# A change to a kernel

A Trainium2 kernel in raw Bass. Each change is traced through the code before it is run; then its result is given, and at the end why.

## The inputs

From the reference program:

~~~python
D_MODEL = 1024
BATCH = 1
SEQ = 128
DEPTH = 2
DEC_BATCH = 1
DEC_SEQ = 2048
PAST_LEN = 128
GRID_W = 64
D_MIX = D_MODEL
BRANCH_W = D_MIX // 4
Q_BLOCK = 128
ROPE_THETA = 10000.0
EPS = 1e-6
MLA_V = 64
MLA_HEADS = BRANCH_W // MLA_V
MLA_NOPE = 64
MLA_ROPE = 32
MLA_QK = MLA_NOPE + MLA_ROPE
MLA_Q_RANK = 192
MLA_KV_RANK = 128
MLA_W = MLA_HEADS * MLA_V
SSD_P = 64
SSD_HEADS = BRANCH_W // SSD_P
SSD_W = SSD_HEADS * SSD_P
SSD_GROUPS = 2
SSD_N = 64
SSD_CONV = 3
SSD_CHUNK = 128
SSD_CONV_CH = SSD_W + 2 * SSD_GROUPS * SSD_N
CF_W = BRANCH_W
CF_K = 31
GQA_HD = 64
GQA_HEADS = BRANCH_W // GQA_HD
GQA_KV_HEADS = 2
GQA_W = GQA_HEADS * GQA_HD
SPLITS = (MLA_Q_RANK, MLA_KV_RANK, MLA_ROPE, MLA_W,
          SSD_CONV_CH, 2 * SSD_HEADS, SSD_W,
          CF_W, CF_W, CF_W,
          GQA_W, GQA_KV_HEADS * GQA_HD, GQA_KV_HEADS * GQA_HD, GQA_W)
IN_W = sum(SPLITS)
kernel_name = 'hybrid_diffusion_mla_ssd_conformer_gqa'
~~~

The reference program's inputs, by name, type and shape:

~~~text
x_prompt: float32 [1, 128, 1024]
x_sample: float32 [1, 2048, 1024]
cache_mla_ckv: float32 [1, 2, 128, 128]
cache_mla_krope: float32 [1, 2, 128, 32]
cache_gqa_k: float32 [1, 2, 128, 2, 64]
cache_gqa_v: float32 [1, 2, 128, 2, 64]
state_ssd: float32 [1, 2, 2, 4, 64, 64]
c: float32 [1, 1024]
c_ctx: float32 [1024]
w_mod: float32 [2, 1024, 3072]
b_mod: float32 [2, 3072]
norm_g: float32 [2, 1024]
w_in: float32 [2, 1024, 2920]
w_out: float32 [2, 1024, 1024]
mla_q_norm_g: float32 [2, 192]
mla_w_uq: float32 [2, 192, 384]
mla_kv_norm_g: float32 [2, 128]
mla_w_ukv: float32 [2, 128, 512]
mla_q_head_g: float32 [2, 96]
mla_k_head_g: float32 [2, 96]
ssd_conv_w: float32 [2, 3, 512]
ssd_conv_b: float32 [2, 512]
ssd_dt_bias: float32 [2, 2, 4]
ssd_a_log: float32 [2, 2, 4]
ssd_d: float32 [2, 4]
ssd_norm_g: float32 [2, 256]
cf_conv_w: float32 [2, 31, 256]
cf_conv_b: float32 [2, 256]
cf_ln_g: float32 [2, 256]
cf_ln_b: float32 [2, 256]
gqa_q_g: float32 [2, 64]
gqa_k_g: float32 [2, 64]
~~~

## The kernel

This version passes the check below. Parts that the changes do not touch are left out, as marked.

~~~python
from contextlib import ExitStack
import numpy as np
import concourse.bass as bass
from concourse import mybir
F32 = mybir.dt.float32
F32R = mybir.dt.float32r
I32 = mybir.dt.int32
ALU = mybir.AluOpType
ACT = mybir.ActivationFunctionType
AX = mybir.AxisListType
P = 128
D = 1024
DC = D // P
DEPTH = 2
LAT = 2048
NLAT = LAT // P
NT = NLAT + 1
# ... lines 18 to 30 left out
KEYS = (NLAT + 1) * P
NMLA = 4
PART_LOADS = ((32, 80), (32, 16))
KW = 31
# ... lines 35 to 50 left out
START = 1
# ... lines 52 to 87 left out
class Banks:
    def __init__(self, nc, x, size):
        self.banks = [[x.enter_context(nc.semaphore(f"bank{b}_{i}")) for i in range(size[b])] for b in range(2)]
# ... lines 91 to 96 left out
    def name(self):
        self.named[self.turn] += 1
        return self.banks[self.turn][self.named[self.turn] - 1]
    def set_back(self, pool, both=False):
        for b in range(2):
            if both or b != self.turn:
                for sem in self.banks[b][:self.named[b]]:
                    pool.sem_clear(sem)
                    pool.sem_inc(sem, START)
class Scope:
    def __init__(self, nc, x, tag, banks=None):
        self.nc, self.x, self.tag, self.sems, self.banks = nc, x, tag, [], banks and banks.take()
    def sb(self, name, shape, dt=F32):
        return self.x.enter_context(self.nc.sbuf_tensor(f"{self.tag}_{name}", shape, dt))
    def ps(self, name, shape):
        return self.x.enter_context(self.nc.psum_tensor(f"{self.tag}_{name}", shape, F32))
    def sem(self, name):
        if self.banks:
            return self.banks.name()
# ... lines 116 to 122 left out
    def block(self):
        if not self.banks:
# ... lines 125 to 145 left out
def modulation_phase(nc, A, K, S, W):
    RING, NB = 4, 6
    with ExitStack() as x:
# ... lines 149 to 161 left out
        small, cond, tanhed, silued, rowed, turned, kept, spread, gated, dch = (
            s.sem(n) for n in ("small", "cond", "tanhed", "silued", "rowed", "turned", "kept", "spread", "gated", "dch"))
# ... lines 164 to 171 left out
        def _(sp):
            def load(i):
                sp.dma_start(w[i % RING][:, :], A["w_mod"][i // DC, (i % DC) * P:(i % DC + 1) * P, :]).then_inc(loaded[i % RING], 16)
            with nc.allow_non_contiguous_dma(reason="small vectors, channels on partitions"):
                sp.dma_start(cc[:, 0, :], A["c"][0].rearrange("(c p) -> p c", p=P)).then_inc(cond, 16)
                sp.dma_start(cc[:, 1, :], A["c_ctx"].rearrange("(c p) -> p c", p=P)).then_inc(cond, 16)
                for i in range(RING):
                    load(i)
# ... lines 180 to 184 left out
            for i in range(RING, DEPTH * DC):
                sp.wait_ge(used, i - RING + 1 + START)
                load(i)
            sp.wait_ge(zeroed, 1 + START)
            W.load_first(sp, A, 0)
            with nc.allow_non_contiguous_dma(reason="narrow zero columns"):
                for a, e in ((0, KW // 2), (KW // 2 + LAT, KW // 2 + YC_CTX), (KW // 2 + YC_CTX + P, S.GR.shape[-1])):
# ... lines 192 to 199 left out
        def _(pool):
            pool.memset(zeros[:, :], 0.0).then_inc(zeroed, 1)
            K.banks.set_back(pool, both=True)
        @block.tensor
        def _(pe):
            def turn(l):
# ... lines 206 to 212 left out
                mm.then_inc(turned, 1)
# ... lines 214 to 243 left out
        def _(dve):
# ... lines 245 to 251 left out
            for l in range(DEPTH):
# ... lines 253 to 259 left out
                dve.wait_ge(turned, l + 1 + START)
# ... lines 261 to 268 left out
                emit(ins, kept, dve, l + 1)
def halves(ap, b):
    q = ap.shape[-1] // 4
    return ap.rearrange("p h (a b q) -> p h a b q", a=2, b=2, q=q)[:, :, :, b, :]
HB = D // 2
GROUP = 2 * P
NGRP = LAT // GROUP
XC_CTX, YC_CTX = LAT + 1, LAT + KW // 2
CHANNELS = ((C_GL, 256), (C_V, 256), (B_XBC, 512))
GATES = ((A_G, 256), (B_Z, 256), (C_G, 256), (D_G, 256))
HEADS = ((A_Q, A_G - A_Q), (B_DT, NDT), (D_Q, D_G - D_Q))
def load_weight_rows(sp, A, l, parts, c, raw, loaded):
    at = 0
    for first, width in parts:
        sp.dma_start(raw[:, at:at + width], A["w_in"][l][c * P:(c + 1) * P, first:first + width]).then_inc(loaded, 16)
        at += width
class InputWeights:
    def __init__(self, nc, x, K, l):
        self.s = Scope(nc, x, f"w_in{l}")
        self.raw = [self.s.sb(f"raw{i}", [P, D]) for i in range(4)]
        self.loaded = K.w_loaded.sems[4 * l:4 * l + 4]
    def load_first(self, sp, A, l):
# ... lines 291 to 296 stand in the diff
class FirstHead:
    def __init__(self, nc, x, l):
        s = Scope(nc, x, f"first{l}")
        self.K1 = s.sb("K1", [P, KEYS], F32R)
        self.Q1 = s.sb("Q1", [P, LAT], F32R)
class OutputAhead:
    def __init__(self, nc, x, l, spare):
        s = Scope(nc, x, f"ahead{l}")
        self.hi, self.lo = s.sb("hi", [P, DC, D], F32R), s.sb("lo", [P, DC, D], F32R)
        self.ng, self.lg, self.lb = (s.sb(n, [P, 256]) for n in ("ng", "lg", "lb"))
        self.raw = [spare[1], spare[3]]
        self.G = [t[:, :] for t in self.raw]
        self.O = [t[:, 0:768] for t in (spare[0], spare[2])]
        self.C = [t[:, 768:D].rearrange("p (f t) -> p f t", f=2) for t in (spare[0], spare[2])]
def h_loads(sweep, n):
    return sweep * ((NT + 1) // 2 if n % 2 == 0 else NT // 2) + n // 2 + 1
def split_high(act, hi, raw, c, width, done):
    act.activation(hi[:, c, 0:width], raw[:, 0:width], ACT.Copy).then_inc(done, 1)
def split_low(dve, hi, lo, raw, c, width, done):
    dve.tensor_tensor(lo[:, c, 0:width], raw[:, 0:width], hi[:, c, 0:width].bitcast(F32), ALU.subtract).then_inc(done, 1)
def channels_phase(nc, A, K, S, l, xin, W):
    hi, lo, hi_next, lo_next = W.hi[0], W.lo[0], W.hi[1], W.lo[1]
    with ExitStack() as x:
# ... lines 320 to 326 stand in the diff
        TG = s.sb("TG", [P, 2, GROUP])
        pss, pv, pr, ptmp = (s.sb(n, [P, 1]) for n in ("pss", "pv", "pr", "ptmp"))
        cw = s.sb("cw", [P, 4, 3])
        cb = s.sb("cb", [P, 4])
# ... lines 331 to 337 stand in the diff
        md = [K.mod[:, l, 1 if m == CTX else 0, :] for m in range(NT)]
        def subs(g):
            return range(2 * g, min(2 * g + 2, NT))
        def width(g):
            return GROUP if g < NGRP else P + 2
        @block.sync
        def _(sp):
            def load_x(m):
                if m >= 2:
                    sp.wait_ge(q["turned"], m - 1 + START)
                sp.dma_start(xt[m % 2][:, :], xin[m * P:(m + 1) * P, :]).then_inc(q[f"x_loaded{m % 2}"], 16)
            load_x(0)
            load_x(1)
            with nc.allow_non_contiguous_dma(reason="taps, channels on partitions"):
                for f in range(4):
                    sp.dma_start(cw[:, f, :], A["ssd_conv_w"][l][:, f * P:(f + 1) * P].rearrange("k p -> p k")).then_inc(q["taps"], 16)
                sp.dma_start(cb[:, :], A["ssd_conv_b"][l].rearrange("(f p) -> p f", p=P)).then_inc(q["taps"], 16)
            def store_h(m):
                sp.wait_ge(q["lo_ready"], m + 1 + START)
                g, u = divmod(m, 2)
                for part, t in enumerate((hh, hl)):
                    sp.dma_start(S.HT[m, :, part, :], t[g % 2][:, u, :, :].rearrange("p c t -> p (c t)").bitcast(F32)).then_inc(q[f"h_stored{g % 2}"], 16)
            def prepared(g):
                for m in subs(g):
                    if m + 2 < NT:
                        load_x(m + 2)
                    store_h(m)
            load_x(2)
            for c in range(4, DC):
                sp.wait_ge(q["w_lo"], c - 3 + START)
                load_weight_rows(sp, A, l, CHANNELS, c, W.raw[c - 4], q[f"rest_loaded{c - 4}"])
                if c == 5:
                    load_x(3)
            for m in range(2):
                store_h(m)
            def store_x(g):
                sp.wait_ge(q["xc_ready"], g + 1 + START)
                sp.dma_start(S.XC[:, :, g * GROUP:g * GROUP + width(g)].rearrange("f p t -> p f t"),
                             XY[:, :, 0:width(g)]).then_inc(q["xc_stored"], 16)
            def load_next(c):
# ... lines 378 to 383 stand in the diff
                if g == 0:
                    sp.wait_ge(q["w_lo"], DC + START)
                if g < 4:
                    load_next(2 * g)
                    load_next(2 * g + 1)
                n = len(subs(g)) * P
                at = g * GROUP if g < NGRP else YC_CTX
                sp.wait_ge(q["g_ready"], g + 1 + START)
                sp.dma_start(S.GR[:, :, KW // 2 + at:KW // 2 + at + n].rearrange("f p t -> p f t"), TG[:, :, 0:n]).then_inc(q["g_stored"], 16)
# ... lines 393 to 398 stand in the diff
            sp.wait_ge(q["xc_stored"], 16 * (NGRP + 1) + START)
        @block.gpsimd
# ... lines 401 to 406 stand in the diff
                pe.wait_ge(q["xn_ready"], m + 1 + START)
                if m:
                    pe.wait_ge(q["hf_steps"], DC * m + START)
                for c in range(DC):
                    mm = pe.transpose(pT[:, c * P:(c + 1) * P], xt[m % 2][:, c * P:(c + 1) * P], K.ident[:, :])
                mm.then_inc(q["turned"], 1)
            def free(k):
                if k < 6:
                    return
                g, i = divmod(k - 6, 4)
                name, value = (("tanh_ready", g + 1), ("g_ready", g + 1), ("xb_ready", 2 * g + 1), ("xb_ready", 2 * g + 2))[i]
                pe.wait_ge(q[name], value + START)
            turn(0)
            turn(1)
            for g in range(NGRP + 1):
                n = len(subs(g))
                pe.wait_ge(q["lo_ready"], 2 * g + n + START)
                if g < NGRP:
                    turn(2 * g + 2)
                for i in range(4):
                    k = 4 * g + i
                    free(k)
                    out = bank[k % 6]
                    for f in range(2):
                        cols = slice((2 * i + f) * P, (2 * i + f + 1) * P)
                        for c in range(DC):
                            if g == 0 and i == 0 and f == 0:
                                pe.wait_ge(q["w_lo"], c + 1 + START)
                            H, L = hh[g % 2][:, 0:n, c, :], hl[g % 2][:, 0:n, c, :]
# ... lines 436 to 439 left out
                    mm.then_inc(q[("gl_done", "v_done", "xb_done", "xb_done")[i]], 1)
# ... lines 441 to 443 left out
        def _(act):
            def square(m):
                act.wait_ge(q[f"x_loaded{m % 2}"], 16 * (m // 2 + 1) + START)
                if m >= 2:
                    act.wait_ge(q["lo_ready"], m - 1 + START)
# ... lines 449 to 455 left out
            def evac(m):
                g, u = divmod(m, 2)
                act.wait_ge(q["turned"], m + 1 + START)
                if u == 0 and g >= 2:
                    act.wait_ge(q["xb_done"], 2 * g - 2 + START)
                    act.wait_ge(q[f"h_stored{g % 2}"], 64 * (g // 2) + START)
                if m >= 2:
                    act.wait_ge(q["lo_ready"], m - 1 + START)
                for c in range(DC):
                    act.activation(hf[m % 2][:, c * P:(c + 1) * P], pT[:, c * P:(c + 1) * P], ACT.Identity,
                                   scale=md[m][:, c:c + 1], bias=md[m][:, DC + c:DC + c + 1]).then_inc(q["hf_steps"], 1)
                act.wait_ge(q["hf_steps"], DC * (m + 1) + START)
                act.activation(hh[g % 2][:, u, :, :].rearrange("p c t -> p (c t)"), hf[m % 2][:, :], ACT.Copy).then_inc(q["hi_ready"], 1)
            def glu(g):
                n = len(subs(g)) * P
                act.wait_ge(q["gl_done"], g + 1 + START)
                act.wait_ge(q["g_stored"], 16 * g + START)
                act.activation(TG[:, :, 0:n], bank[4 * g % 6][:, :, 0:n], ACT.Tanh, scale=0.5).then_inc(q["tanh_ready"], 1)
            def history(g):
                old = XB[(g - 1) % 2]
                act.wait_ge(q["xb_ready"], 2 * g + START)
# ... lines 477 to 479 left out
            def evac_x(g, j):
                n = len(subs(g)) * P
                at = 2 if g < NGRP else 3
                act.wait_ge(q["xb_done"], 2 * g + j + 1 + START)
                if g >= 2 and j == 0:
                    act.wait_ge(q["xy_ready"], g - 1 + START)
                act.activation(XB[g % 2][:, 2 * j:2 * j + 2, at:at + n], bank[(4 * g + 2 + j) % 6][:, :, 0:n], ACT.Copy).then_inc(q["xb_ready"], 1)
# ... lines 487 to 495 left out
            for c in range(DC):
                act.wait_ge(W.loaded[c] if c < 4 else q[f"rest_loaded{c - 4}"], 16 * len(CHANNELS) + START)
                split_high(act, hi, W.raw[c % 4], c, D, q["w_hi"])
# ... lines 499 to 502 left out
            for g in range(NGRP + 1):
                first = 2 * g + 2
                if g < NGRP:
# ... lines 506 to 514 left out
                if 1 <= g <= 4:
                    for c in (2 * g - 2, 2 * g - 1):
                        act.wait_ge(q[f"next_loaded{c % 2}"], 16 * len(GATES) * (c // 2 + 1) + START)
                        split_high(act, hi_next, W.raw[c % 2], c, D, q["next_hi"])
                if g < NGRP and first + 1 < NT:
# ... lines 520 to 526 left out
            silu(NGRP)
        @block.vector
        def _(dve):
# ... lines 530 to 545 left out
            def low(m):
                g, u = divmod(m, 2)
                dve.wait_ge(q["hi_ready"], m + 1 + START)
                flat = [t[g % 2][:, u, :, :].rearrange("p c t -> p (c t)") for t in (hl, hh)]
                dve.tensor_tensor(flat[0], hf[m % 2][:, :], flat[1].bitcast(F32), ALU.subtract).then_inc(q["lo_ready"], 1)
            def glu(g):
                n = len(subs(g)) * P
                dve.wait_ge(q["tanh_ready"], g + 1 + START)
                dve.wait_ge(q["v_done"], g + 1 + START)
                dve.scalar_tensor_tensor(TG[:, :, 0:n], TG[:, :, 0:n], 1.0, bank[(4 * g + 1) % 6][:, :, 0:n],
                                         ALU.add, ALU.mult).then_inc(q["g_ready"], 1)
            def conv_x(g):
                X, w_ = XB[g % 2], width(g)
                dve.wait_ge(q["xb_ready"], 2 * g + 2 + START)
                dve.wait_ge(q["hist_ready" if g else "padded"], max(g, 1) + START)
                if g == NGRP:
# ... lines 562 to 587 left out
            dve.wait_ge(q["taps"], 16 * 5 + START)
            setup(dve.tensor_scalar(cw[:, :, :], cw[:, :, :], 0.5, None, ALU.mult))
            setup(dve.tensor_scalar(cb[:, :], cb[:, :], 0.5, None, ALU.mult))
            for c in range(DC):
                dve.wait_ge(q["w_hi"], c + 1 + START)
                split_low(dve, hi, lo, W.raw[c % 4], c, D, q["w_lo"])
# ... lines 594 to 596 left out
            for g in range(NGRP + 1):
                first = 2 * g + 2
                if g < NGRP:
                    if first + 1 < NT:
                        rms_scale(first + 1)
                    low(first)
                if g:
                    conv_x(g - 1)
                glu(g)
                if 1 <= g <= 4:
                    for c in (2 * g - 2, 2 * g - 1):
                        dve.wait_ge(q["next_hi"], c + 1 + START)
                        split_low(dve, hi_next, lo_next, W.raw[c % 2], c, D, q["next_lo"])
                if g:
                    conv_silu(g - 1)
                if g < NGRP and first + 1 < NT:
                    if first + 2 < NT:
                        rms_scale(first + 2)
                    low(first + 1)
            conv_x(NGRP)
            conv_silu(NGRP)
def gates_phase(nc, A, K, S, l, W):
    hi, lo, hi_next, lo_next = W.hi[1], W.lo[1], W.hi[0], W.lo[0]
    wide = sum(w for _, w in HEADS)
    ALL = YC_CTX + P
# ... lines 622 to 636 stand in the diff
        loads = lambda n: h_loads(2 * l, n)
# ... lines 638 to 647 stand in the diff
                if c >= 2:
                    sp.wait_ge(q["next_lo"], c - 1 + START)
                with nc.allow_non_contiguous_dma(reason="eight step columns"):
                    load_weight_rows(sp, A, l, HEADS, c, W.raw[c % 2], q[f"next_loaded{c % 2}"])
            load_next(0)
            load_next(1)
            def store_conv(i):
                sp.wait_ge(q["conv_ready"], i + 1 + START)
                sp.dma_start(S.YC[:, :, i * WIN:(i + 1) * WIN].rearrange("f p t -> p f t"), GY[:, :, :]).then_inc(q["conv_stored"], 16)
            for n in range(NT):
                sp.wait_ge(q["gt_ready"], 2 * n + 2 + START)
                sp.dma_start(S.G[n * P:(n + 1) * P, :], GT[n % 2][:, :]).then_inc(q[f"gt_stored{n % 2}"], 16)
                if n == NLAT // 2:
                    store_conv(0)
                if 3 <= n < 3 + DC - 2:
                    load_next(n - 1)
            store_conv(1)
            sp.wait_ge(q["gt_stored0"], 16 * (NT + 1) // 2 + START)
            sp.wait_ge(q["gt_stored1"], 16 * NLAT // 2 + START)
# ... lines 667 to 678 stand in the diff
                pe.wait_ge(ht_loaded[n % 2], 16 * loads(n))
                for h in range(2):
                    k = 2 * n + h
                    if k >= 8:
                        pe.wait_ge(q["gt_ready"], k - 7 + START)
                    cols = slice(h * HB, (h + 1) * HB)
                    for c in range(DC):
                        H, L = ht[n % 2][:, 0, c, :], ht[n % 2][:, 1, c, :]
                        pe.matmul(b[k % 8][:, :], H, hi[:, c, cols], start=(c == 0), stop=False)
                        pe.matmul(b[k % 8][:, :], H, lo[:, c, cols], start=False, stop=False)
                        mm = pe.matmul(b[k % 8][:, :], L, hi[:, c, cols], start=False, stop=(c == DC - 1))
                    mm.then_inc(q["done"], 1)
        @block.scalar
        def _(act):
            for k in range(2 * NT):
                act.wait_ge(q["done"], k + 1 + START)
                if k >= 2:
                    act.wait_ge(q["gt_ready"], k - 1 + START)
                act.activation(TH[k % 2][:, :], b[k % 8][:, :], ACT.Tanh, scale=0.5).then_inc(q["tanh_ready"], 1)
                if k % 2 and 6 <= k < 6 + 2 * DC:
                    c = (k - 6) // 2
                    act.wait_ge(q[f"next_loaded{c % 2}"], 16 * len(HEADS) * (c // 2 + 1) + START)
                    split_high(act, hi_next, W.raw[c % 2], c, wide, q["next_hi"])
        @block.vector
# ... lines 703 to 709 stand in the diff
                    dve.wait_ge(q[f"win_loaded{i}"], 16 + START)
                    dve.wait_ge(q["conv_stored"], 16 * i + START)
                for f in range(2):
                    y = GY[:, f, :]
                    if k == 0:
                        conv(dve.tensor_scalar(y, win[i][:, f, 0:WIN], fw[:, f, 0:1], fb[:, f:f + 1], ALU.mult, ALU.add))
                        continue
                    final = k == KW - 1 and f == 1
                    if final:
                        conv.settle()
                    ins = dve.scalar_tensor_tensor(y, win[i][:, f, k:k + WIN], fw[:, f, k:k + 1], y, ALU.mult, ALU.add)
                    if final:
                        ins.then_inc(q["conv_ready"], 1)
# ... lines 723 to 729 stand in the diff
                    dve.wait_ge(q["tanh_ready"], k + 1 + START)
                    if h == 0 and n >= 2:
# ... lines 732 to 738 stand in the diff
                    if k % 2 and 6 <= k < 6 + 2 * DC:
                        c = (k - 6) // 2
                        dve.wait_ge(q["next_hi"], c + 1 + START)
                        split_low(dve, hi_next, lo_next, W.raw[c % 2], c, wide, q["next_lo"])
def heads_phase(nc, A, K, S, l, W):
    hi, lo = W.hi[0], W.lo[0]
    NE = A_G + NDT
    with ExitStack() as x:
        s = Scope(nc, x, f"head{l}", K.banks)
        wuq = s.sb("wuq", [QK, 2, 4 * QK])
        wukv = s.sb("wukv", [P, 4 * P])
        gq = s.sb("gq", [P, QR])
# ... lines 751 to 757 stand in the diff
        junk = [s.sb(f"junk{i}", [P, A_G]) for i in range(2)]
        ss, v, r, tmp = (s.sb(n, [P, 16]) for n in ("ss", "v", "r", "tmp"))
        krss = [s.sb(f"krss{i}", [P, 1]) for i in range(2)]
        ql = s.sb("ql", [P, QR])
        ck = s.sb("ck", [P, KVR])
        LT = s.sb("LT", [P, 3, P])
        qsq = s.sb("qsq", [P, 4, QK])
        KV = s.sb("KV", [P, 4, P])
        ksq = s.sb("ksq", [P, 4, NOPE])
        gsq = [s.sb(f"gsq{i}", [P, 6, HD]) for i in range(2)]
        QKt = s.sb("QKt", [P, 8, QK])
        GN = s.sb("GN", [P, 6, HD])
        GR = s.sb("GR", [P, 6, HD])
        t1 = s.sb("t1", [P, 6, HD])
        t2 = s.sb("t2", [P, 6, HD])
        m1 = s.sb("m1", [P, 8, ROPE])
        m2 = s.sb("m2", [P, 8, ROPE])
        QST = s.sb("QST", [QK, 2, 4, P], F32R)
        KST = s.sb("KST", [QK, 2, 4, P], F32R)
        GST = s.sb("GST", [P, 3, 2, P], F32R)
        bE, bD, bL, bU, bK, bQ, bR, bG = (s.ps(n, [P, 512]) for n in ("bE", "bD", "bL", "bU", "bK", "bQ", "bR", "bG"))
        names = ("small gains_loaded gains rp_loaded0 rp_loaded1 t0_done t3_done s1_done s2_done s3_done s5_done "
                 "e0_ready e3_ready lt_ready sq_ready qst_ready kst_ready gst_ready qlow_ready klow_ready glow_ready "
                 "norm_steps qlck_ready q_steps qk_ready qkr_ready g_steps gn_ready gr_ready "
                 "dt_stored0 dt_stored1 v3_stored0 v3_stored1 v_stored q_stored k_stored g_stored out_stored").split()
        q = {n: s.sem(n) for n in names}
        ht_loaded = K.ht_loaded
        loads = lambda n: h_loads(2 * l + 1, n)
        block = s.block()
        @block.sync
        def _(sp):
            def load_rope(n):
                sp.dma_start(rp[n % 2][:, :], A["rope"][n * P:(n + 1) * P, :]).then_inc(q[f"rp_loaded{n % 2}"], 16)
            with nc.allow_non_contiguous_dma(reason="broadcast gains"):
                sp.dma_start(wuq[:, :, :], A["mla_w_uq"][l].rearrange("(a p) n -> p a n", a=2)).then_inc(q["small"], 16)
                sp.dma_start(wukv[:, :], A["mla_w_ukv"][l]).then_inc(q["small"], 16)
                sp.dma_start(gq[:, :], A["mla_q_norm_g"][l].partition_broadcast(P)).then_inc(q["gains_loaded"], 16)
                sp.dma_start(gkv[:, :], A["mla_kv_norm_g"][l].partition_broadcast(P)).then_inc(q["gains_loaded"], 16)
                for i, (mla, gqa) in enumerate((("mla_q_head_g", "gqa_q_g"), ("mla_k_head_g", "gqa_k_g"))):
                    sp.dma_start(qkg[:, i, :], A[mla][l].partition_broadcast(P)).then_inc(q["gains_loaded"], 16)
                    sp.dma_start(gg[:, i, :], A[gqa][l].partition_broadcast(P)).then_inc(q["gains_loaded"], 16)
            load_rope(0)
            load_rope(1)
            for n in range(NT + 2):
                if n < NT:
                    rows = slice(n * P, (n + 1) * P)
                    sp.wait_ge(q["e0_ready"], n + 1 + START)
                    sp.dma_start(S.DT[rows, :], E0[n % 2][:, A_G:NE]).then_inc(q[f"dt_stored{n % 2}"], 16)
                if 1 <= n <= NT:
                    sp.wait_ge(q["sq_ready"], n + START)
                    sp.dma_start(S.V[0:4, :, n, :].rearrange("h p d -> p h d"), KV[:, :, NOPE:P]).then_inc(q["v_stored"], 16)
                if n < NT:
                    sp.wait_ge(q["e3_ready"], n + 1 + START)
# ... lines 811 to 816 left out
                if n >= 2:
# ... lines 818 to 824 left out
                                 KST[:, :, :, :].rearrange("r s h t -> r (s h) t").bitcast(F32)).then_inc(q["k_stored"], 16)
                    sp.wait_ge(q["glow_ready"], m + 1 + START)
                    for o in range(2):
                        part = slice(o * HD, (o + 1) * HD)
                        sp.dma_start(S.QG[o, :, :, :, tok].rearrange("k s r t -> r (k s) t"),
                                     GST[part, 0:2, :, :].rearrange("r k s t -> r (k s) t").bitcast(F32)).then_inc(q["g_stored"], 16)
                        sp.dma_start(S.KG[o, :, :, key].rearrange("s r t -> r s t"),
                                     GST[part, 2, :, :].bitcast(F32)).then_inc(q["g_stored"], 16)
                if n == CTX:
                    sp.dma_start(A["new_mla_krope"][0, l], E0[n % 2][:, A_R:A_R + ROPE]).then_inc(q["out_stored"], 16)
                    sp.dma_start(A["new_gqa_v"][0, l], E3[n % 2][:, 6:8, :]).then_inc(q["out_stored"], 16)
                    sp.wait_ge(q["qlck_ready"], n + 1 + START)
                    sp.dma_start(A["new_mla_ckv"][0, l], ck[:, :]).then_inc(q["out_stored"], 16)
                if n == NT:
                    sp.wait_ge(q["gn_ready"], NT + START)
                    sp.dma_start(A["new_gqa_k"][0, l], GN[:, 4:6, :]).then_inc(q["out_stored"], 16)
            sp.wait_ge(q["dt_stored0"], 16 * (NT + 1) // 2 + START)
            sp.wait_ge(q["dt_stored1"], 16 * NLAT // 2 + START)
            sp.wait_ge(q["v3_stored0"], 32 * (NT + 1) // 2 + START)
            sp.wait_ge(q["v3_stored1"], 32 * NLAT // 2 + START)
            for name, per in (("v_stored", 16), ("q_stored", 16), ("k_stored", 16), ("g_stored", 64)):
                sp.wait_ge(q[name], per * NT + START)
# ... lines 847 to 858 stand in the diff
                for c in range(DC):
                    H, L = ht[n % 2][:, 0, c, :], ht[n % 2][:, 1, c, :]
                    pe.matmul(out, H, hi[:, c, a:e], start=(c == 0), stop=False)
                    pe.matmul(out, H, lo[:, c, a:e], start=False, stop=False)
                    mm = pe.matmul(out, L, hi[:, c, a:e], start=False, stop=(c == DC - 1))
                return mm
            for n in range(NT + 2):
                if n < NT:
                    pe.wait_ge(ht_loaded[n % 2], 16 * loads(n))
                    pe.wait_ge(q["e0_ready"], n + START)
                    project(n, bE[:, 0:NE], 0, NE).then_inc(q["t0_done"], 1)
                if 1 <= n <= NT:
                    pe.wait_ge(q["small"], 32 + START)
                    pe.wait_ge(q["lt_ready"], n + START)
                    pe.wait_ge(q["qk_ready"], n - 1 + START)
                    pe.wait_ge(q["sq_ready"], n - 1 + START)
                    for a in range(2):
                        pe.matmul(bU[:, 0:4 * QK], LT[0:QK, a, :], wuq[:, a, :], start=(a == 0), stop=(a == 1))
                    pe.matmul(bK[:, :], LT[:, 2, :], wukv[:, :], start=True, stop=True).then_inc(q["s2_done"], 1)
                if n >= 2:
                    pe.wait_ge(q["qkr_ready"], n - 1 + START)
# ... lines 880 to 889 left out
                if n < NT:
                    pe.wait_ge(q["e3_ready"], n + START)
                    project(n, bD[:, :], NE, NE + 512).then_inc(q["t3_done"], 1)
# ... lines 893 to 898 left out
        def _(act):
            def square(out, src, n, total):
                return act.activation(out, src, ACT.Square, scale=float(n) ** -0.5, accum_out=total)
            for n in range(NT + 2):
# ... lines 903 to 919 left out
                if n >= 2:
# ... lines 921 to 926 left out
                    act.wait_ge(q["g_stored"], 64 * (n - 2) + START)
                    act.activation(GST[:, :, 0, :], bG[:, 0:3 * P].rearrange("p (k t) -> p k t", k=3), ACT.Copy).then_inc(q["gst_ready"], 1)
                if n < NT:
                    act.wait_ge(q["t3_done"], n + 1 + START)
# ... lines 931 to 1018 left out
    before = [g for g in range(h % 2, h + 1, 2)]
    return l * 2 * (first + rest) + sum(first if g < NMLA else rest for g in before)
def scan_phase(nc, A, K, S, l, F, spare):
# ... lines 1022 to 1025 left out
    BACK = [CTX] + list(range(NLAT - 1, -1, -1))
    FWD = [CTX] + list(range(NLAT))
    PIECES = [(1537, NT * P + 2), (1025, 1537), (513, 1025), (1, 513)]
    with ExitStack() as x:
        s = Scope(nc, x, f"scan{l}", K.banks)
# ... lines 1031 to 1035 left out
        SB = s.sb("SB", [P, NLAT, W4])
# ... lines 1037 to 1061 left out
        names = ("small skip_loaded zeroed s_loaded z_loaded x_loaded0 x_loaded1 x_loaded2 x_loaded3 t_ready u_ready ln_ready "
                 "init_turned init_ready da_ready sums_done factors_ready weights_ready turned xt_ready xd_ready "
# ... lines 1064 to 1083 left out
        def _(sp):
            with nc.allow_non_contiguous_dma(reason="narrow rows"):
# ... lines 1086 to 1096 left out
            for i in range(1, 4):
                a, b = PIECES[i]
                sp.dma_start(X[:, :, a:b], S.XC[:, :, a:b].rearrange("f p t -> p f t")).then_inc(q[f"x_loaded{i}"], 16)
                if i == 1:
                    with nc.allow_non_contiguous_dma(reason="broadcast gain"):
# ... lines 1102 to 1132 left out
        def _(pool):
# ... lines 1134 to 1139 left out
            K.banks.set_back(pool)
# ... lines 1141 to 1144 left out
        def _(pe):
            def turn(i):
# ... lines 1147 to 1153 left out
                mm.then_inc(q["turned"], 1)
# ... lines 1155 to 1212 left out
            for i in range(NLAT):
# ... lines 1214 to 1230 left out
            pe.wait_ge(q["bs_ready"], NLAT - 1 + START)
# ... lines 1232 to 1239 left out
            pe.wait_ge(q["bs_ready"], NLAT + START)
# ... lines 1241 to 1250 left out
        def _(act):
# ... lines 1252 to 1256 left out
            def copy(i):
                act.wait_ge(q["turned"], i + 1 + START)
# ... lines 1259 to 1326 left out
        def _(dve):
# ... lines 1328 to 1347 left out
            emit(dve.tensor_copy(SB[:, NLAT - 1, :], pY[:, W4:2 * W4]), q["init_ready"], dve, 2)
# ... lines 1349 to 1357 left out
            def update(new, old, decay, made_, done):
                for h in range(4):
                    ins = dve.scalar_tensor_tensor(diagonal(new, h), diagonal(old, h), decay[h // 2 * HD:h // 2 * HD + HD, h:h + 1],
                                                   diagonal(made_, h), ALU.mult, ALU.add)
                    if h == 3:
                        ins.then_inc(done, 1)
            def first_state(new, made_, done):
# ... lines 1365 to 1367 left out
                ins.then_inc(done, 1)
# ... lines 1369 to 1388 left out
            for i in range(NLAT):
                n = BACK[i]
                if i + 1 < NLAT:
# ... lines 1392 to 1403 left out
            def weigh(k):
                n = FWD[k]
                if k == 0:
                    dve.wait_ge(q["xt_ready"], NT + START)
                    dve.wait_ge(q["bst_done"], NLAT + START)
# ... lines 1409 to 1411 left out
            def masks(k):
                dve.wait_ge(q["scores_done"], k + 1 + START)
                banks = pG[:, :].rearrange("p (g c) -> p g c", g=2)[:, :, 0:P]
                dve.tensor_tensor(G[:, :, :, :], banks.unsqueeze(1).broadcast_to([P, 2, 2, P]),
# ... lines 1416 to 1454 left out
def attention_phase(nc, A, K, S, l, F, O, spare):
    NKT = NLAT + 1
# ... lines 1457 to 1467 left out
    with ExitStack() as x:
        s = Scope(nc, x, f"attn{l}", K.banks)
# ... lines 1470 to 1492 left out
        names = ("v_loaded0 v_loaded1 zeroed ones ones_set st_done exp_done pv_done acc_done "
                 "p1_done red_done negm_ready mrow_done mrow_ready ot_copied den_done rden_ready turned o_ready "
# ... lines 1495 to 1497 left out
        def loads(h, part):
            return head_loads(l, h, part)
        @block.sync
        def _(sp):
# ... lines 1502 to 1516 left out
            with nc.allow_non_contiguous_dma(reason="broadcast gains"):
# ... lines 1518 to 1561 left out
        def _(pool):
            def load(h):
                par, (a, b) = h % 2, K.qk_loaded[h % 2]
                if is_mla(h):
                    khi, klo, qhi, qlo = S.KM[0, h], S.KM[1, h], S.QM[0, h], S.QM[1, h]
                    if h:
                        pool.dma_start(K1[par][0:QK, :], khi[:, 0:KEYS]).then_inc(a, 16)
                        pool.dma_start(Q1[par][0:QK, :], qhi[:, 0:LAT]).then_inc(a, 16)
                    pool.dma_start(K2[par][0:QK, :], klo[:, 0:KEYS]).then_inc(b, 16)
                    pool.dma_start(Q2[par][0:QK, :], qlo[:, 0:LAT]).then_inc(b, 16)
                else:
                    o, pair = h % 2, (h - NMLA) // 2
                    khi, klo, qhi, qlo = S.KG[pair, 0], S.KG[pair, 1], S.QG[o, pair, 0], S.QG[o, pair, 1]
                    keys, toks = slice(0, KEYS), slice(0, LAT)
                    for half in range(2):
                        pool.dma_start(K1[par][half * HD:(half + 1) * HD, :], khi[:, keys]).then_inc(a, 16)
                    pool.dma_start(Q1[par][0:HD, :], qhi[:, toks]).then_inc(a, 16)
                    pool.dma_start(Q2[par][HD:P, :], qhi[:, toks]).then_inc(a, 16)
                    pool.dma_start(Q1[par][HD:P, :], qlo[:, toks]).then_inc(a, 16)
                    pool.dma_start(K2[par][HD:P, :], klo[:, keys]).then_inc(b, 16)
            zero, summed, ones = Chain(pool, q["zeroed"]), Chain(pool, q["c_summed"]), Chain(pool, q["ones"])
            load(0)
# ... lines 1584 to 1586 left out
            load(1)
            K.banks.set_back(pool)
# ... lines 1589 to 1592 left out
            for h in range(2, NH):
# ... lines 1594 to 1597 left out
                load(h)
        @block.tensor
        def _(pe):
# ... lines 1601 to 1664 left out
            def turn(B):
# ... lines 1666 to 1669 left out
                mm.then_inc(q["turned"], 1)
# ... lines 1671 to 1694 left out
            pe.wait_ge(K.qk_loaded[0][0], loads(0, 0))
# ... lines 1696 to 1698 left out
            pe.wait_ge(K.qk_loaded[0][1], loads(0, 1))
            pe.wait_ge(q["ones"], 2 + START)
            for B in range(NSB):
# ... lines 1702 to 1706 left out
                if b == PER - 1 and not last:
                    for part in range(2):
                        pe.wait_ge(K.qk_loaded[(h + 1) % 2][part], loads(h + 1, part))
# ... lines 1710 to 1743 left out
        def _(act):
# ... lines 1745 to 1757 left out
            def copy_ot(B):
                act.wait_ge(q["pv_done"], (B + 1) * NKT + START)
                if B:
                    act.wait_ge(q["turned"], B + START)
                act.activation(OTs[:, :], OT[:, :], ACT.Copy).then_inc(q["ot_copied"], 1)
            def output(B, half):
                act.wait_ge(q["turned"], B + 1 + START)
# ... lines 1765 to 1875 left out
def output_phase(nc, A, K, S, l, xin, xout, ahead, W):
    with ExitStack() as x:
        s = Scope(nc, x, f"out{l}", K.banks)
# ... lines 1879 to 1899 left out
        pg_ready, lo_ready = s.sem("pg_ready"), s.sem("lo_ready")
# ... lines 1901 to 1907 left out
        def walk(eng, body):
            for n in range(2):
                body(n, n, 0, True, True)
            with eng.Fori(0, NLAT // 2 - 2) as j:
                for u in range(2):
                    body(j * 2 + (u + 2), u, j + 1, True, True)
            body(NLAT - 2, 0, NLAT // 2 - 1, True, True)
            body(NLAT - 1, 1, NLAT // 2 - 1, True, False)
            body(CTX, 0, NLAT // 2, False, False)
        @block.sync
        def _(sp):
            def load(n, par):
                rows = bass.ds(n * P, P)
                sp.dma_start(C[par][:, :, :], S.YC[:, :, bass.ds(YC_CTX if is_ctx(n) else n * P, P)].rearrange("f p t -> p f t")).then_inc(loaded[par], 16)
                sp.dma_start(O[par][:, :], S.O[rows, :]).then_inc(loaded[par], 16)
                sp.dma_start(G[par][:, :], S.G[rows, :]).then_inc(loaded[par], 16)
# ... lines 1924 to 1926 left out
            load(2, 0)
            load(3, 1)
            for k in range(2):
                sp.dma_start(gate[:, k, :], S.GATE[2 * l + k, :, :]).then_inc(gains, 16)
            def load_later(n, par):
                sp.wait_ge(og_ready, n - 1 + START)
                sp.wait_ge(pg_ready, 2 * n - 2 + START)
                load(n, par)
# ... lines 1935 to 1944 left out
            if W is not None:
                W.load_first(sp, A, l + 1)
            with sp.Fori(0, NLAT // 2 - 3) as j:
                for u in range(2):
                    body(j * 2 + (u + 2), u, True, True)
            body(NLAT - 4, 0, True, True)
            body(CTX - 3, 1, True, True)
            body(NLAT - 2, 0, False, True)
            body(NLAT - 1, 1, False, True)
            body(CTX, 0, False, False)
            sp.wait_ge(stored[0], 16 * (NT + 1) // 2 + START)
            sp.wait_ge(stored[1], 16 * NLAT // 2 + START)
        @block.tensor
        def _(pe):
            def turn_conv(n, par, cnt):
                pe.wait_ge(loaded[par], cnt * 48 + START)
                pe.wait_ge(lo_ready, (0 if isinstance(n, int) and n < 2 else n - 1) + START)
# ... lines 1962 to 1970 left out
            def body(n, par, cnt, turn_next=True, conv_next=True):
                pe.wait_ge(lo_ready, n + 1 + START)
# ... lines 1973 to 1989 left out
            with pe.Fori(0, NLAT // 2 - 2) as j:
                for u in range(2):
                    body(j * 2 + (u + 2), u, j + 1)
            body(NLAT - 2, 0, NLAT // 2 - 1)
            body(NLAT - 1, 1, NLAT // 2 - 1, True, False)
            body(CTX, 0, NLAT // 2, False, False)
# ... lines 1996 to 2011 left out
        def _(dve):
# ... lines 2013 to 2037 left out
            def low(n, par):
                dve.wait_ge(ot_ready, n + 1 + START)
                emit(dve.tensor_tensor(oTl[par][:, :, :].rearrange("p c t -> p (c t)"), pT[par][:, :],
                                       oTh[par][:, :, :].rearrange("p c t -> p (c t)").bitcast(F32), ALU.subtract),
                     lo_ready, dve, n + 1)
# ... lines 2043 to 2058 left out
        def _(pool):
# ... lines 2060 to 2069 left out
            def body(n, par, j, more, ahead):
                if ahead:
                    gates(n + 2, par, j + 1)
                if isinstance(n, int) and n == 1:
                    K.banks.set_back(pool)
            walk(pool, body)
INPUTS = {
# ... lines 2077 to 2084 left out
    "cf_conv_w": (DEPTH, KW, 256), "cf_conv_b": (DEPTH, 256), "cf_ln_g": (DEPTH, 256),
# ... lines 2086 to 2092 left out
class Scratch:
    def __init__(self, nc):
# ... lines 2095 to 2103 left out
        self.HT = dram("HT", NT, P, 2, DC * P)
        self.GATE = dram("GATE", 2 * DEPTH, P, D)
        self.XC = dram("XC", 4, P, NT * P + 2)
        self.GR = dram("GR", 2, P, YC_CTX + P + 1 + KW - 1)
# ... lines 2108 to 2110 left out
class Persistent:
    def __init__(self, nc, x):
        def sb(name, shape):
            return x.enter_context(nc.sbuf_tensor(name, shape, F32))
# ... lines 2115 to 2119 left out
        self.banks = Banks(nc, x, BANK)
# ... lines 2121 to 2123 left out
        self.ht_loaded = [x.enter_context(nc.semaphore(f"ht_loaded{i}")) for i in range(2)]
        self.qk_loaded = [[x.enter_context(nc.semaphore(f"qk_loaded{i}{part}")) for part in "ab"] for i in range(2)]
def build(nc, A):
    S = Scratch(nc)
    with ExitStack() as x:
        K = Persistent(nc, x)
# ... lines 2130 to 2132 left out
        W = InputWeights(nc, weights, K, 0)
        modulation_phase(nc, A, K, S, W)
        for l in range(DEPTH):
            xin = A["x"] if l == 0 else S.X1
            xout = A["y"] if l == DEPTH - 1 else S.X1
            with ExitStack() as second:
                W.add_parts(second)
                channels_phase(nc, A, K, S, l, xin, W)
                gates_phase(nc, A, K, S, l, W)
            heads_phase(nc, A, K, S, l, W)
            weights.close()
            W = InputWeights(nc, weights, K, l + 1)
            with ExitStack() as first:
                F = FirstHead(nc, first, l)
                scan_phase(nc, A, K, S, l, F, W.raw)
                with ExitStack() as ahead:
                    O = OutputAhead(nc, ahead, l, W.raw)
                    attention_phase(nc, A, K, S, l, F, O, W.raw)
                    output_phase(nc, A, K, S, l, xin, xout, O, W if l + 1 < DEPTH else None)
# ... lines 2152 to 2159 left out
    A, feeds = {}, {}
    for n, shape in INPUTS.items():
        A[n] = nc.dram_tensor(f"in_{n}", shape, F32, kind="ExternalInput").ap()
        feeds[f"in_{n}"] = np.ascontiguousarray(arrays[n])
    for n, shape in OUTPUTS.items():
        A[n] = nc.dram_tensor(f"out_{n}", shape, F32, kind="ExternalOutput").ap()
# ... lines 2166 to 2169 left out
~~~

## The check

Each version is built for the chip and then run in the instruction-level simulator with its race detector on. The run must end, and the outputs must be finite and agree with the reference within bounds. A version can fail by a data race, a semaphore race, a deadlock, NaN or inf, wrong values, a read of memory that it has not written, or a refusal by the build. The simulator fills memory that was never written with NaN and refuses most reads of bytes that still belong to an earlier tile.

## Change 1, to the kernel above

~~~diff
--- before.py
+++ after.py
@@ -291,6 +291,8 @@
         for c in range(4):
             load_weight_rows(sp, A, l, CHANNELS, c, self.raw[c], self.loaded[c])
     def add_parts(self, second):
+        self.turned = [self.s.sb(f"turned{i}", [P, 2, DC, P], F32R) for i in range(2)]
+        self.fw, self.fb = self.s.sb("fw", [P, 2, KW]), self.s.sb("fb", [P, 2])
         self.hi, self.lo = [self.s.sb("hi0", [P, DC, D], F32R)], [self.s.sb("lo0", [P, DC, D], F32R)]
         for name, parts in (("hi1", self.hi), ("lo1", self.lo)):
             parts.append(second.enter_context(self.s.nc.sbuf_tensor(f"{self.s.tag}_{name}", [P, DC, D], F32R)))
@@ -320,7 +322,7 @@
         s = Scope(nc, x, f"chan{l}", K.banks)
         xt = [s.sb(f"xt{i}", [P, D]) for i in range(2)]
         hf = [s.sb(f"hf{i}", [P, D]) for i in range(2)]
-        hh = [s.sb(f"hh{i}", [P, 2, DC, P], F32R) for i in range(2)]
+        hh = W.turned
         hl = [s.sb(f"hl{i}", [P, 2, DC, P], F32R) for i in range(2)]
         XB = [s.sb(f"XB{i}", [P, 4, 2 + GROUP]) for i in range(2)]
         XY, XH = (W.raw[i][:, :].rearrange("p (f t) -> p f t", f=4) for i in (2, 3))
@@ -331,7 +333,7 @@
         pT = s.ps("pT", [P, D])
         bank = [s.ps(f"b{i}", [P, 2, GROUP]) for i in range(6)]
         names = ("x_loaded0 x_loaded1 taps rest_loaded0 rest_loaded1 rest_loaded2 rest_loaded3 next_loaded0 next_loaded1 next_hi next_lo w_hi w_lo ss_ready rms_steps r_ready xn_ready turned "
-                 "hf_steps hi_ready lo_ready h_stored0 h_stored1 gl_done v_done xb_done tanh_ready g_ready g_stored xb_ready "
+                 "fw_loaded hf_steps hi_ready lo_ready h_stored0 h_stored1 gl_done v_done xb_done tanh_ready g_ready g_stored xb_ready "
                  "padded hist_ready setup conv_steps xy_ready xh_ready xc_ready xc_stored").split()
         q = {n: s.sem(n) for n in names}
         block = s.block()
@@ -378,6 +380,10 @@
                 if c >= 2:
                     sp.wait_ge(q["next_lo"], c - 1 + START)
                 load_weight_rows(sp, A, l, GATES, c, W.raw[c % 2], q[f"next_loaded{c % 2}"])
+            with nc.allow_non_contiguous_dma(reason="taps, channels on partitions"):
+                for f in range(2):
+                    sp.dma_start(W.fw[:, f, :], A["cf_conv_w"][l][:, f * P:(f + 1) * P].rearrange("k p -> p k")).then_inc(q["fw_loaded"], 16)
+                sp.dma_start(W.fb[:, :], A["cf_conv_b"][l].rearrange("(f p) -> p f", p=P)).then_inc(q["fw_loaded"], 16)
             for g in range(NGRP + 1):
                 if g < NGRP:
                     prepared(g + 1)
@@ -393,6 +399,7 @@
                 if g:
                     store_x(g - 1)
             store_x(NGRP)
+            sp.wait_ge(q["fw_loaded"], 48 + START)
             sp.wait_ge(q["h_stored0"], 32 * (NGRP + 1) + START)
             sp.wait_ge(q["h_stored1"], 32 * NGRP + START)
             sp.wait_ge(q["g_stored"], 16 * (NGRP + 1) + START)
@@ -401,6 +408,10 @@
         def _(pool):
             pool.memset(XB[0][:, :, 0:2], 0.0).then_inc(q["padded"], 1)
             K.banks.set_back(pool)
+            pool.wait_ge(q["xb_done"], 2 * NGRP + START)
+            pool.wait_ge(q["h_stored0"], 64 + START)
+            pool.wait_ge(q["h_stored1"], 32 * NGRP + START)
+            pool.dma_start(hh[1][:, :, :, :].rearrange("p s c t -> p s (c t)"), S.HT[0, :, :, :]).then_inc(K.ht_loaded[0], 16)
         @block.tensor
         def _(pe):
             def turn(m):
@@ -622,15 +633,14 @@
     WIN = ALL // 2 + ALL % 2
     with ExitStack() as x:
         s = Scope(nc, x, f"gate{l}", K.banks)
-        ht = [s.sb(f"ht{i}", [P, 2, DC, P], F32R) for i in range(2)]
+        ht = [W.turned[1], W.turned[0]]
         TH = [s.sb(f"TH{i}", [P, HB]) for i in range(2)]
         GT = [s.sb(f"GT{i}", [P, D]) for i in range(2)]
         win = [s.sb(f"win{i}", [P, 2, WIN + KW - 1]) for i in range(2)]
         GY = s.sb("GY", [P, 2, WIN])
-        fw = s.sb("fw", [P, 2, KW])
-        fb = s.sb("fb", [P, 2])
+        fw, fb = W.fw, W.fb
         b = [s.ps(f"b{i}", [P, HB]) for i in range(8)]
-        names = ("win_loaded0 win_loaded1 taps next_loaded0 next_loaded1 next_hi next_lo done tanh_ready gt_ready "
+        names = ("win_loaded0 win_loaded1 next_loaded0 next_loaded1 next_hi next_lo done tanh_ready gt_ready "
                  "gt_stored0 gt_stored1 setup conv_steps conv_ready conv_stored").split()
         q = {n: s.sem(n) for n in names}
         ht_loaded = K.ht_loaded
@@ -638,10 +648,6 @@
         block = s.block()
         @block.sync
         def _(sp):
-            with nc.allow_non_contiguous_dma(reason="taps, channels on partitions"):
-                for f in range(2):
-                    sp.dma_start(fw[:, f, :], A["cf_conv_w"][l][:, f * P:(f + 1) * P].rearrange("k p -> p k")).then_inc(q["taps"], 16)
-                sp.dma_start(fb[:, :], A["cf_conv_b"][l].rearrange("(f p) -> p f", p=P)).then_inc(q["taps"], 16)
             for i in range(2):
                 sp.dma_start(win[i][:, :, :], S.GR[:, :, i * WIN:i * WIN + WIN + KW - 1].rearrange("f p t -> p f t")).then_inc(q[f"win_loaded{i}"], 16)
             def load_next(c):
@@ -667,12 +673,13 @@
             sp.wait_ge(q["conv_stored"], 32 + START)
         @block.gpsimd
         def _(pool):
-            for n in range(NT):
-                if n >= 2:
-                    pool.wait_ge(q["done"], 2 * (n - 1) + START)
-                pool.dma_start(ht[n % 2][:, :, :, :].rearrange("p s c t -> p s (c t)"), S.HT[n, :, :, :]).then_inc(ht_loaded[n % 2], 16)
-                if n == 1:
-                    K.banks.set_back(pool)
+            def load(tile, m):
+                pool.dma_start(tile[:, :, :, :].rearrange("p s c t -> p s (c t)"), S.HT[m, :, :, :]).then_inc(ht_loaded[m % 2], 16)
+            load(ht[1], 1)
+            K.banks.set_back(pool)
+            for n in range(2, NT + 2):
+                pool.wait_ge(q["done"], 2 * (n - 1) + START)
+                load(ht[n % 2], n % NT)
         @block.tensor
         def _(pe):
             for n in range(NT):
@@ -703,7 +710,6 @@
         def _(dve):
             setup = Chain(dve, q["setup"])
             conv = Lagged(dve, q["conv_steps"])
-            dve.wait_ge(q["taps"], 16 * 3 + START)
             setup(dve.tensor_scalar(fw[:, :, :], fw[:, :, :], 0.5, None, ALU.mult))
             def tap(i, k):
                 if k == 0:
@@ -723,7 +729,9 @@
                     else:
                         conv(ins)
             taps = [(i, k) for i in range(2) for k in range(KW)]
-            done = 0
+            done = 2
+            for i, t in taps[:done]:
+                tap(i, t)
             for n in range(NT):
                 for h in range(2):
                     k = 2 * n + h
@@ -732,7 +740,7 @@
                         dve.wait_ge(q[f"gt_stored{n % 2}"], 16 * (n // 2) + START)
                     dve.scalar_tensor_tensor(GT[n % 2][:, h * HB:(h + 1) * HB], TH[k % 2][:, :], 1.0, b[k % 8][:, :],
                                              ALU.add, ALU.mult).then_inc(q["gt_ready"], 1)
-                    upto = len(taps) * (k + 1) // (2 * NT)
+                    upto = min(len(taps), 2 + len(taps) * (k + 1) // (2 * NT - 1))
                     for i, t in taps[done:upto]:
                         tap(i, t)
                     done = upto
@@ -751,7 +759,7 @@
         gkv = s.sb("gkv", [P, KVR])
         qkg = s.sb("qkg", [P, 2, QK])
         gg = s.sb("gg", [P, 2, HD])
-        ht = [s.sb(f"ht{i}", [P, 2, DC, P], F32R) for i in range(2)]
+        ht = W.turned
         rp = [s.sb(f"rp{i}", [P, RT]) for i in range(2)]
         E0 = [s.sb(f"E0{i}", [P, NE]) for i in range(2)]
         E3 = [s.sb(f"E3{i}", [P, 8, HD]) for i in range(2)]
@@ -847,12 +855,10 @@
             sp.wait_ge(q["out_stored"], 64 + START)
         @block.gpsimd
         def _(pool):
-            for n in range(NT):
-                if n >= 2:
-                    pool.wait_ge(q["t3_done"], n - 1 + START)
+            K.banks.set_back(pool)
+            for n in range(2, NT):
+                pool.wait_ge(q["t3_done"], n - 1 + START)
                 pool.dma_start(ht[n % 2][:, :, :, :].rearrange("p s c t -> p s (c t)"), S.HT[n, :, :, :]).then_inc(ht_loaded[n % 2], 16)
-                if n == 1:
-                    K.banks.set_back(pool)
         @block.tensor
         def _(pe):
             def project(n, out, a, e):
~~~

### Trace

1. The diff, hunk by hunk.
 - `add_parts`: adds `turned0/1` ([P,2,DC,P] F32R, 8192 B each per partition), `fw` and `fb` in the weights' scope.
 - `channels_phase`: `hh` becomes `W.turned`; semaphore `fw_loaded` is added.
 - Its sync block: three loads into `W.fw`/`W.fb`, and a final wait of 48.
 - Its gpsimd block: three waits, then `S.HT[0]` into `hh[1]` on `K.ht_loaded[0]`.
 - `gates_phase`: `ht = [W.turned[1], W.turned[0]]`, and `fw, fb` come from W. The `taps` semaphore, its loads and its wait go.
 - Gates gpsimd: loads tile 1, tiles 2..16, then tiles 0 and 1 again for the heads.
 - Gates vector: two taps before the loop; `upto` has a new formula.
 - `heads_phase`: `ht = W.turned`; its loads of tiles 0 and 1 go, and `set_back` moves to the front.

2. Lifetime and space. `turned`, `fw`, `fb` enter the weights stack before `hi1`/`lo1` enter `second`, and they live until `weights.close()` after the heads. `hh` and both `ht` pairs took the same 16384 B in their own phases, so each phase's peak grows only by fw and fb: 2·31·4 + 2·4 = 256 B. The growth is small and the persistent sizes are left out.

3. Semaphore names. Channels now names 39, where it named 38 before; heads names 38. `BANK` stands in left-out lines, so whether slot 39 exists cannot be settled from the print. Nothing printed shows a shortage.

4. Could the early load overwrite `hh[1]` while it is in use? Odd groups use it, the last being g=7. `xb_done` gains 2 per group, so `2 * NGRP` = 16 means g=7's matmuls are done. `h_stored1` gains 64 per odd group, and 32·8 = 256 covers all four. Group 8 uses `hh[0]`. The source `S.HT[0]` is stored under `h_stored0`: group 0 contributes 64, and group 2's stores follow an evacuation that itself waits for 64. Thus 64 means that tile 0 has landed. This closes.

5. Who writes fw and fb before gates reads them? The channels loads add 3·16 = 48, and sync waits `48 + START` before its block ends. Gates then scales fw once by 0.5, on a copy loaded afresh for each l. `Chain` is left out, but its call on the setup instruction is unchanged.

6. Which tile lands where in gates? Tile 0 is in turned[1] = gates `ht[0]`. `load(ht[1], 1)` fills turned[0]. At n=2 the wait is done ≥ 2 and the load goes to `ht[0]`. At n=16 it waits for 30 and fills `ht[0]`. At n=17 it waits for 32 and puts tile 0 in `ht[1]` = turned[0]; at n=18 it waits for 34 and puts tile 1 in `ht[0]` = turned[1]. Heads reads turned[0] for tile 0 and turned[1] for tile 1. The placement is right, and each wait covers the last reader of its buffer.

7. Are the totals right? `ht_loaded[0]` has 9 loads for gates (tiles 0,2,..,16), and the tenth is the heads' tile 0; `loads(0)` in sweep 1 is 9+0+1 = 10. `ht_loaded[1]` has 8, then the ninth, and `loads(1)` = 8+0+1 = 9. Both match.

8. Can two loads on one of these semaphores be in flight at once? Load n=16 (issued after done 30) counts on `ht_loaded[0]`. Load n=17 is m=0, also on `ht_loaded[0]`, and is issued after done 32, which shows only that tile 15 was consumed. TensorE's wait for 16·9 on tile 16 may still be pending. The Trainium skill's page "DMA: Bandwidth & Descriptors" says that a later DMA's early engine completions can fill an earlier one's count when both share a semaphore. So the wait for tile 16 can be met by the wrong increments. This is a possible semaphore race near the end of gates, if the run gets there.

9. The tap schedule. `taps` has 2·31 = 62 entries; index 30 is (0,30) and index 31 is (1,0). The new `upto` is min(62, 2 + 62(k+1)//33):
 - k=0: 2+1 = 3.
 - k=14: 2 + 930//33 = 2+28 = 30.
 - k=15: 2 + 992//33 = 2+30 = 32, so taps 30 and 31 run here.
 - k=32: 2+62 = 64, cut to 62. All taps are issued.

10. Does tap(1,0) at k=15 meet its wait? It executes `dve.wait_ge(q["conv_stored"], 16 * i + START)` with i=1, so it needs the completion of `store_conv(0)`. Sync issues that store under `if n == NLAT // 2`, n=8, after `sp.wait_ge(q["gt_ready"], 2 * n + 2 + START)`, which is 18 increments. VectorE adds one `gt_ready` per k before that k's taps. At k=15 it has issued 16.

11. Could anything else supply the missing two? Only the `scalar_tensor_tensor` into GT increments `gt_ready`, on VectorE, and those for k=16 and k=17 stand behind the blocked tap in VectorE's own stream. VectorE waits for `conv_stored`; sync waits for `gt_ready`. Sync issues no `store_conv(0)` earlier. This is a closed cycle.

12. The old formula as a control: 62(k+1)//34 gives 1054//34 = 31 at k=16 and 1116//34 = 32 at k=17. Tap(1,0) then followed the eighteenth `gt_ready`, exactly what sync needs. The new rate and the two-tap head start bring it two steps forward.

13. Heads. `set_back` now comes first and resets the gates bank. Tile 2 waits `t3_done` ≥ 1, which means tile 0 is consumed; tile 16 waits for 15, which means tile 14 is consumed. `ht_loaded` is persistent and outside the banks. The block boundary lines are left out, but channels also resets at its start.

14. Weighing. The cycle of steps 10 and 11 holds on every schedule at k=15 of the first gates phase. The race of step 8 needs done ≥ 32, which is never reached, since TensorE stalls behind `gt_ready`. The forecast is a deadlock between VectorE and the sync engine in layer 0's gates phase.

Verdict before the run: it deadlocks (chance of passing: 3 in 100).

### Result

The version deadlocked.

~~~text
DeadlockException: Deadlock detected!
simulate(): machine quiescent with 43 timeline(s) still parked — deadlock:
  core 0 I-4337: parked on SemWait { wait: SyncWait { sync_type: semaphore, id: 155, ant_name: Some("bank1_5"), wait_mode: sem_ge_imm, wait_value: Some(6), wait_reg: None }, receive_overhead_ns: 0 }
  core 0 I-4475: parked on SemWait { wait: SyncWait { sync_type: semaphore, id: 156, ant_name: Some("bank1_6"), wait_mode: sem_ge_imm, wait_value: Some(27), wait_reg: None }, receive_overhead_ns: 8 }
  core 0 I-5092: parked on SemWait { wait: SyncWait { sync_type: semaphore, id: 158, ant_name: Some("bank1_8"), wait_mode: sem_ge_imm, wait_value: Some(18), wait_reg: None }, receive_overhead_ns: 29 }
~~~

## Trying a fix

Steps 10 and 11 have the right knot, but the message, cut after three of its 43 waits, places sync one turn earlier. The sixth gates name is `next_lo`: `bank1_5` at 6 is sync in `load_next(6)` at n=7, 5 + START. `bank1_6` at 27 is gpsimd's `done` for n=14; `bank1_8` at 18 is TensorE's `gt_ready` for k=24. At k=15 tap(1,0) waits for `conv_stored` before the `split_low` of c=4 that gives that fifth `next_lo`; sync reaches `store_conv(0)` only at n=8. The new `upto` set this off. The store must precede `load_next(6)`, so moving it to n=7 keeps the new tap rate. Step 8's race is real too: load n=17 needs tile 16's increments to have arrived, since `done` at 32 proves only tile 15 consumed.

~~~diff
--- before.py
+++ after.py
@@ -664,5 +664,5 @@
                 sp.wait_ge(q["gt_ready"], 2 * n + 2 + START)
                 sp.dma_start(S.G[n * P:(n + 1) * P, :], GT[n % 2][:, :]).then_inc(q[f"gt_stored{n % 2}"], 16)
-                if n == NLAT // 2:
+                if n == NLAT // 2 - 1:
                     store_conv(0)
                 if 3 <= n < 3 + DC - 2:
@@ -679,4 +679,6 @@
             K.banks.set_back(pool)
             for n in range(2, NT + 2):
+                if n == NT:
+                    pool.wait_ge(ht_loaded[0], 16 * loads(NLAT))
                 pool.wait_ge(q["done"], 2 * (n - 1) + START)
                 load(ht[n % 2], n % NT)
~~~

At n=7 sync needs 16 `gt_ready`, all given before k=15's taps, and tap (0,30) gives `conv_ready` before tap(1,0) waits. The preceding `load_next(5)` needs four `next_lo`, complete at k=13. The gpsimd wait counts nine loads in layer 0 and 27 in layer 1, all issued earlier, so it closes no cycle. The main risk is a fault in the heads or in layer 1 that the deadlock hid. Chance of passing: 84 in 100.

The patched version passed the check.

The pass confirms that moving the store cures the deadlock with the new tap rate kept; the patched version was not run on a chip. No run tested the gpsimd wait alone, and none reported step 8's race. With that wait, tile 0's load for the heads starts only after tile 16 has landed. Reading the three semaphores as `next_lo`, `done` and `gt_ready` rests in part on `take`, which stands in left-out lines; the printed counts fit that reading.

## Why change 1 failed

The rule comes from the code: each stream is in order, so two streams stop for good when each waits for an increment that stands behind the other's wait. A chip would hang too. Before the change tap(1,0) came at k=17, after the c=4 split and the eighteenth `gt_ready`, so sync could pass its prefetch and reach the store.

For step 8 the rule is that an increment which a wait does not count must be ordered after that wait or after the increments it counted. The try's "needs tile 16's increments to have arrived" can be met in another way: ordering load n=17 after TensorE's wait for tile 16 would also do.

The trace in hindsight. The forecast was right. Steps 9 and 10 decided it: tap(1,0) falls at k=15 while its store stands at n=8.

Step 11 is false where it says "sync waits for `gt_ready`": sync stops earlier, in `load_next(6)` at n=7. The shortage of two `gt_ready` is real, but it is a second barrier that sync does not reach.

Step 2 is false where it says that each phase's peak grows by 256 B: gates already held its own `fw` and `fb`, so only channels and heads grow by that. It did not bear on the result.

Step 8's shared count was not reached in the failing run, as step 14 says. The code supports it: loads n=16 and n=17 both add to `ht_loaded[0]`, and nothing ordered the second after tile 16's wait or its landing. The patched version orders it, so its pass does not show what the check would have said without that wait.

The failing run got through the channels phase, so step 3's doubt about slot 39 is settled; that step rested on the left-out `BANK`, and step 13 partly on left-out block boundaries.

To carry over. When a change moves work to earlier loop trips, find each wait in that work and check that the other engine issues the matching increment before any wait of its own, prefetch waits included, that needs something later in the moved stream.
